# A change to a kernel

A Trainium2 kernel in Tile. Each change is traced through the code before it is run; then its result is given, and at the end why.

## The inputs

From the reference program:

~~~python
D_MODEL = 1024
BATCH = 1
SEQ = 1024
DEPTH = 1
SSD_EXPAND = 2
D_INNER = SSD_EXPAND * D_MODEL
SSD_HEAD_DIM = 64
SSD_HEADS = D_INNER // SSD_HEAD_DIM
SSD_GROUPS = 4
SSD_HEADS_PER_GROUP = SSD_HEADS // SSD_GROUPS
SSD_STATE = 128
SSD_CONV = 4
SSD_CHUNK = 128
SSD_CONV_DIM = D_INNER + 2 * SSD_GROUPS * SSD_STATE
MLA_HEADS = 16
MLA_Q_LORA = 256
MLA_KV_LORA = 128
MLA_NOPE = 64
MLA_ROPE = 32
MLA_QK_DIM = MLA_NOPE + MLA_ROPE
MLA_V_DIM = 64
MLA_WIDTH = MLA_HEADS * MLA_V_DIM
ROPE_THETA = 10000.0
ATTN_Q_BLOCK = 128
D_FF = 2816
FFN_CONV = 3
NORM_EPS = 1e-6
OFF_Z = D_INNER
OFF_XBC = OFF_Z + SSD_CONV_DIM
OFF_DT = OFF_XBC + SSD_HEADS
OFF_QA = OFF_DT + MLA_Q_LORA
OFF_KVA = OFF_QA + MLA_KV_LORA
OFF_KR = OFF_KVA + MLA_ROPE
IN_COLS = OFF_KR + 2 * D_MODEL
kernel_name = "hybrid_ssd_mla_gated_convffn"
~~~

The reference program's inputs, by name, type and shape:

~~~text
x: float32 [1, 1024, 1024]
norm_mix_g: float32 [1, 1024]
w_in: float32 [1, 1024, 7616]
conv_ssd_w: float32 [1, 4, 3072]
conv_ssd_b: float32 [1, 3072]
dt_bias: float32 [1, 32]
a_log: float32 [1, 32]
d_skip: float32 [1, 32]
ssd_norm_g: float32 [1, 2048]
w_ssd_proj: float32 [1, 2048, 1024]
q_a_norm_g: float32 [1, 256]
w_uq: float32 [1, 256, 1536]
kv_a_norm_g: float32 [1, 128]
w_ukv: float32 [1, 128, 2048]
q_norm_g: float32 [1, 96]
k_norm_g: float32 [1, 96]
w_mla_proj: float32 [1, 1024, 1024]
gate_b: float32 [1, 2048]
w_o: float32 [1, 1024, 1024]
norm_ffn_g: float32 [1, 1024]
w_up: float32 [1, 1024, 5632]
conv_ffn_w: float32 [1, 3, 5632]
conv_ffn_b: float32 [1, 5632]
w_down: float32 [1, 2816, 1024]
~~~

## The kernel

This version passes the check below. Parts that the changes do not touch are left out, as marked.

~~~python
from contextlib import ExitStack
import numpy as np
import concourse.bass as bass
import concourse.tile as tile
from concourse import mybir
from concourse._compat import with_exitstack
F32 = mybir.dt.float32
F32R = mybir.dt.float32r
I32 = mybir.dt.int32
AF = mybir.ActivationFunctionType
ALU = mybir.AluOpType
AX = mybir.AxisListType
PSUM = bass.MemoryType.PSUM
P = 128
T = 1024
NT = T // P
D = 1024
KD = D // P
EPS = 1e-6
NEG = -1.0e30
HEADS = 32
GROUPS = 4
MH = 16
FFT = 22
QSCALE = 96.0 ** -0.5
CG_MIX = 0
CG_CONVW = CG_MIX + 8
CG_CONVB = CG_CONVW + 24 * 4
CG_GATEB = CG_CONVB + 24
CG_SSDG = CG_GATEB + 16
CG_DSKIP = CG_SSDG + 16
CG_QA = CG_DSKIP + 16
CG_KVA = CG_QA + 2
CG_QG = CG_KVA + 1
CG_KG = CG_QG + 1
CG_FFNG = CG_KG + 1
CG_FW = CG_FFNG + 8
CG_FB = CG_FW + 44 * 3
CG_DTB = CG_FB + 44
CG_ALOG = CG_DTB + 32
CG_QR = CG_ALOG + 32
CG_KR = CG_QR + 32
NCOL = CG_KR + 32
CC_ID = 0
CC_TRI = CC_ID + 128
CC_ONE = CC_TRI + 128
NCON = CC_ONE + 128
PACE = (
    "30030000000000000g080212018000011100522073110011303000010111011001011111000010000100001000002000"
    "011020014110120010100200001102001001011001011001121111000010000100000010001010010020121110100010"
    "510101001101000100001101011001011111100010000100000010001010010010230030102110200201001101000001"
    "011100011101011111000010100000100000101010010010121120110010620201001100000000011001110101011111"
    "100010000100000010001010010010021110111010310201001100000001011001011101012220000010000000010010"
    "001010010010021120111010510201001101000001021001011001120111100010000100000010001010010010031110"
    "110111100201001100001000011001011101021111200010000010000002000000000001000000000010000001000200"
# ... lines 56 to 58 left out
WARM = 16
@with_exitstack
def tile_hybrid_layer(ctx: ExitStack, tc: tile.TileContext, x, cols, cons, w_main, w_small, w_uq, w_ukv,
                      w_ssd, w_mla, w_o, w_up, w_down, out, pace=PACE):
    nc = tc.nc
    V, S, G, PE = nc.vector, nc.scalar, nc.gpsimd, nc.tensor
    const = ctx.enter_context(tc.tile_pool(name="const", bufs=1))
    dram = ctx.enter_context(tc.tile_pool(name="dram", bufs=1, space=bass.MemoryType.DRAM))
    wpool = ctx.enter_context(tc.tile_pool(name="wpool", bufs=2))
    lt = ctx.enter_context(tc.tile_pool(name="lt", bufs=3))
    hp = ctx.enter_context(tc.tile_pool(name="hp", bufs=16))
    pl = ctx.enter_context(tc.tile_pool(name="pl", bufs=2, space=PSUM))
    ac_d = dram.tile([NT, HEADS, P], F32, name="ac_d")
    at_d = dram.tile([D, T], F32, name="at_d")
    l_d = dram.tile([4 * MH, 256], F32, name="l_d")
    y_d = dram.tile([2 * D, T], F32, name="y_d")
    z_d = dram.tile([2 * D, T], F32, name="z_d")
    g_d = dram.tile([2 * D, T], F32, name="g_d")
    m_d = dram.tile([D, T], F32, name="m_d")
    x2_d = dram.tile([T, D], F32, name="x2_d")
    cl = const.tile([P, NCOL], F32, name="cl")
    cn = const.tile([P, NCON], F32, name="cn")
# ... lines 81 to 83 left out
    hgb = const.tile([P, 16], F32, name="hgb")
    hds = const.tile([P, 16], F32, name="hds")
    qg = const.tile([P, 1], F32, name="qg")
    dtt = const.tile([P, NT, HEADS], F32, name="dtt")
    dte = const.tile([P, NT, HEADS], F32, name="dte")
    acum = const.tile([P, NT, HEADS], F32, name="acum")
    cdec = const.tile([P, NT, HEADS], F32, name="cdec")
    def col(c):
        return cl[:, c:c + 1]
    def hs_(half):
        return slice(half * 512, half * 512 + 512)
    def rsqrt_mean(dst, ss, n):
        w = dst.shape[1]
        v = const.tile([P, 16], F32, name="rsv", bufs=1)[:, 0:w]
        a = const.tile([P, 16], F32, name="rsa", bufs=1)[:, 0:w]
        V.tensor_scalar(v, ss, 1.0 / n, EPS, op0=ALU.mult, op1=ALU.add)
        V.tensor_scalar(dst.bitcast(I32), v.bitcast(I32), 1, None, op0=ALU.logical_shift_right)
        V.tensor_scalar(dst.bitcast(I32), dst.bitcast(I32), -1.0, float(0x5F3759DF), op0=ALU.mult, op1=ALU.add)
        for _ in range(3):
            V.scalar_tensor_tensor(a, dst, -0.5, v, op0=ALU.mult, op1=ALU.mult)
            V.tensor_tensor(a, a, dst, op=ALU.mult)
            V.scalar_tensor_tensor(dst, a, 1.5, dst, op0=ALU.add, op1=ALU.mult)
    def behind(name):
        ins = nc.cur_bb.bb.instructions[-1]
        if name:
            tc.add_manual_dep(ins, name, mybir.DependencyInfo(
                mybir.DependencyClass.NoSync, mybir.DependencyReason.DATA), reason="order")
        return ins.name
    def last(engine):
        return [ins for ins in nc.cur_bb.bb.instructions if ins.engine == engine][-1].name
    def raw_load(src, k, s, raw):
        nc.sync.dma_start(out=raw, in_=src[k * P:(k + 1) * P, s])
        return raw
    def ordered_split(raw):
        t = act_tile()
        a, v = last(mybir.EngineType.Activation), last(mybir.EngineType.DVE)
        S.copy(t[:, 0, :], raw)
        behind(a)
        V.tensor_sub(t[:, 1, :], raw, t[:, 0, :].bitcast(F32))
        behind(v)
        return t
    def split(raw, hi, lo, eng=None):
        S.copy(hi, raw)
        (eng or V).tensor_sub(lo, raw, hi.bitcast(F32))
    w_eng = [G]
    def load_split(src, n, hi, lo):
        raw = wpool.tile([P, 512], F32, name="wraw", bufs=2)[:, 0:n]
        nc.sync.dma_start(out=raw, in_=src)
        split(raw, hi, lo, w_eng[0])
    def load_w(src, shape):
        hi = wpool.tile(shape, F32R, name="whi")
        lo = wpool.tile(shape, F32R, name="wlo")
        n = shape[1] // 2
        for j in range(2):
            s = slice(j * n, (j + 1) * n)
            flat = "p a b -> p (a b)"
            load_split(src[:, s, :].rearrange(flat), 512, hi[:, s, :].rearrange(flat), lo[:, s, :].rearrange(flat))
        return hi, lo
    def mm3(ps, a, b, first, last, **more):
        (ah, al), (bh, bl) = a, b
        PE.matmul(ps, lhsT=ah, rhs=bh, start=first, stop=False, **more)
        PE.matmul(ps, lhsT=ah, rhs=bl, start=False, stop=False, **more)
        PE.matmul(ps, lhsT=al, rhs=bh, start=False, stop=last, **more)
    def act_tile():
        return hp.tile([P, 2, 512], F32R, name="h")
    def load_act(src, r0, s):
        raw = lt.tile([P, 512], F32, name="lt")
        nc.sync.dma_start(out=raw, in_=src[r0:r0 + P, s])
        t = act_tile()
        split(raw, t[:, 0, :], t[:, 1, :])
        return t
    def steps(ws, acts, ps, ks, n):
        for k in ks:
            hi, lo = ws[k // KD]
            mm3(ps, (hi[:, k % KD, :], lo[:, k % KD, :]), (acts[k][:, 0, :], acts[k][:, 1, :]), k == 0, k == n - 1)
            yield True
    def lin_tile():
        return pl.tile([P, 512], F32, name="lin")
    def drain(gens):
        for g in gens:
            for _ in g:
                pass
    background = []
    places = [0]
    def advance(n):
        while n > 0 and background:
            r = next(background[0], None)
            if r is None:
                background.pop(0)
            elif not r:
                return
            else:
                n -= 1
    def fill():
        i = places[0]
        places[0] += 1
        advance(int(pace[i], 36) if i < len(pace) else 0)
    def flush(left=0):
        while len(background) > left:
            for _ in background[0]:
                assert _
            background.pop(0)
    def norm(tiles, outs, pool, ss=None, junk=None, group=1, alternate=None):
        for i0 in range(0, 4, group):
            st = pool.tile([P, 4, group], F32, name="nst")
            for i in range(group):
                if ss is not None:
                    V.tensor_reduce(st[:, 0, i:i + 1], ss[:, i0 + i, :], axis=AX.X, op=ALU.add)
                elif i % 2:
                    V.scalar_tensor_tensor(junk[1], tiles[i0 + i], 1.0, tiles[i0 + i], op0=ALU.mult, op1=ALU.mult,
                                           accum_out=st[:, 0, i:i + 1])
                else:
                    S.activation(junk[0], tiles[i0 + i], AF.Square, accum_out=st[:, 0, i:i + 1])
                yield
            v, r, a = st[:, 1, :], st[:, 2, :], st[:, 3, :]
# ... lines 199 to 207 left out
            for i in range(group):
                if (ss is None if alternate is None else alternate) and i % 2:
                    S.activation(outs[i0 + i], tiles[i0 + i], AF.Copy, scale=r[:, i:i + 1])
                else:
                    V.tensor_scalar(outs[i0 + i], tiles[i0 + i], r[:, i:i + 1], None, op0=ALU.mult)
                yield
    def transposed(tiles, k, gcol, psp, name="tps"):
        ps = psp.tile([P, 512], F32, name=name)
        for i in range(4):
            PE.transpose(ps[:, i * P:(i + 1) * P], tiles[i][:, k * P:(k + 1) * P], ident)
        t = act_tile()
        S.activation(t[:, 0, :], ps, AF.Copy, scale=col(gcol + k))
        V.scalar_tensor_tensor(t[:, 1, :], ps, col(gcol + k), t[:, 0, :].bitcast(F32),
                               op0=ALU.mult, op1=ALU.subtract)
        return t
    mctx = ctx.enter_context(ExitStack())
    mp = mctx.enter_context(tc.tile_pool(name="mp", bufs=1))
    qah = mp.tile([P, 2, T], F32R, name="qah")
    qal = mp.tile([P, 2, T], F32R, name="qal")
    kvh = mp.tile([P, T], F32R, name="kvh")
    kvl = mp.tile([P, T], F32R, name="kvl")
    krr = mp.tile([P, NT, 32], F32, name="krr")
    krs = mp.tile([P, NT], F32, name="krs")
    rq = mp.tile([P, 4, NT, 16], F32, name="rq")
# ... lines 232 to 234 left out
    def gate_tile(ct):
        w = gate0[0] if ct == 0 else load_w(w_main[40 + ct], [P, KD, P])
        for half in range(2):
            while len(h[half]) < KD:
                yield False
            ps = lin_tile()
            yield from steps([w], h[half], ps, range(KD), KD)
            gt = lt.tile([P, 512], F32, name="lt")
            S.activation(gt, ps, AF.Tanh, bias=hgb[:, ct:ct + 1], scale=0.5)
            nc.sync.dma_start(out=g_d[ct * P:(ct + 1) * P, hs_(half)], in_=gt)
    pend = []
    def later():
        while pend:
            pend.pop(0)()
    held = []
    staged = []
    def release():
        for dst, t in held:
            nc.sync.dma_start(out=dst, in_=t)
        held.clear()
    def z_tiles(*cts):
        ws = [load_w(w_main[ct], [P, KD, P]) for ct in cts]
        i = 0
        for half in range(2):
            for w, ct in zip(ws, cts):
                ps = lin_tile()
                for _ in steps([w], h[half], ps, range(KD), KD):
                    if cts[-1] == 15 and i % 2 == 0:
                        if 14 <= i < 30:
                            at.append(ordered_split(staged.pop(0)))
                        if 8 <= i < 24:
                            k = (i - 8) // 2
                            raw = dp.tile([P, 512], F32, name="rb", bufs=3) if k % 5 < 3 else \
                                dp.tile([P, 512], F32, name="nb")
# ... lines 269 to 271 left out
                zt = lt.tile([P, 512], F32, name="lt")
# ... lines 273 to 280 left out
    bp = bctx.enter_context(tc.tile_pool(name="bp", bufs=1))
    bps = bctx.enter_context(tc.tile_pool(name="bps", bufs=2, space=PSUM))
    with tc.tile_pool(name="ap", bufs=2) as apool, tc.tile_pool(name="bls", bufs=4, space=PSUM) as bls:
        sm = bp.tile([P, NT, 448], F32, name="sm")
        sq = sm.rearrange("p a b -> p (a b)")
        sq = [sq[:, 1536:2560], sq[:, 2560:3584]]
        xs = [apool.tile([P, D], F32, name="xt", bufs=8) for _ in range(NT)]
        ws = [(bp.tile([P, 2, 448], F32R, name="shi", bufs=4), bp.tile([P, 2, 448], F32R, name="slo", bufs=4))
# ... lines 289 to 294 left out
        def small_load(k):
            raws.append(apool.tile([P, 448], F32, name="wsraw", bufs=3) if k % 5 > 1 else
                        wpool.tile([P, 512], F32, name="wraw", bufs=2)[:, 0:448])
            nc.sync.dma_start(out=raws[k], in_=w_small[:, k, :])
# ... lines 299 to 303 left out
        def small_split(k):
            hi, lo = ws[k // 2]
            S.copy(hi[:, k % 2, :], raws[k])
            G.tensor_sub(lo[:, k % 2, :], raws[k], hi[:, k % 2, :].bitcast(F32))
            if k + 5 < KD:
                small_load(k + 5)
        ss = bp.tile([P, 2, NT], F32, name="lss")
        def small(half, k, banks):
            hi, lo = ws[k // 2]
            for i in range(4):
                tk = slice(i * P, (i + 1) * P)
                mm3(banks[i][:, :448], (h[half][k][:, 0, tk], h[half][k][:, 1, tk]), (hi[:, k % 2, :], lo[:, k % 2, :]),
                    k == 0, k == KD - 1)
        for _ in range(WARM):
            PE.transpose(bps.tile([P, 512], F32, name="tps")[:, 0:P], ident, ident)
# ... lines 319 to 323 left out
        for half in range(2):
            tiles = xs[4 * half:4 * half + 4]
            banks = [bls.tile([P, 512], F32, name="bl") for _ in range(4)]
# ... lines 327 to 347 left out
            for i in range(4):
                t = 4 * half + i
                S.copy(sm[:, t, :], banks[i][:, :448])
                junk = bp.tile([P, 384], F32, name="ljunk", bufs=1)
# ... lines 352 to 358 left out
    rr = bp.tile([P, 2, NT], F32, name="lrr")
    rsqrt_mean(rr[:, 0, :], ss[:, 0, :], 256)
    rsqrt_mean(rr[:, 1, :], ss[:, 1, :], 128)
    for half in range(2):
# ... lines 363 to 367 left out
    for half in range(2):
        for b in range(3):
            fill()
            ps = bps.tile([P, 512], F32, name="tps")
# ... lines 372 to 378 left out
    bq = bctx.enter_context(tc.tile_pool(name="bq", bufs=1))
    tabs = bq.tile([P, 256], F32, name="tabs")
# ... lines 381 to 383 left out
    rk = bq.tile([P, 4, NT, 16], F32, name="rk")
# ... lines 385 to 392 left out
    sq = bq.tile([P, NT, 32], F32, name="krsq")
    V.tensor_tensor(sq, kr, kr, op=ALU.mult)
    V.tensor_reduce(krs, sq, axis=AX.X, op=ALU.add)
    tmp = bq.tile([P, NT, 16], F32, name="krtmp")
# ... lines 397 to 402 left out
    v = bq.tile([P, NT, HEADS], F32, name="dv")
    e = bq.tile([P, NT, HEADS], F32, name="de")
    u = bq.tile([P, NT, HEADS], F32, name="du")
# ... lines 406 to 408 left out
    V.tensor_tensor(e, e, v, op=ALU.min)
    S.activation(e, e, AF.Exp)
    V.tensor_scalar(u, e, 2.0, None, op0=ALU.add)
    V.reciprocal(u, u)
    V.tensor_tensor(e, e, u, op=ALU.mult)
    V.tensor_tensor(u, e, e, op=ALU.mult)
# ... lines 415 to 417 left out
    V.scalar_tensor_tensor(dtt, dtt, 1.0, e, op0=ALU.add, op1=ALU.mult)
    V.tensor_scalar(v, v, 0.0, None, op0=ALU.max)
    V.scalar_tensor_tensor(dtt, dtt, 2.0, v, op0=ALU.mult, op1=ALU.add)
    ea = bq.tile([P, HEADS], F32, name="ea")
# ... lines 422 to 425 left out
    ps = bps.tile([P, 512], F32, name="tps")
    PE.matmul(ps[:, 0:256], lhsT=tri, rhs=va, start=True, stop=True)
    S.copy(acum.rearrange("p t h -> p (t h)"), ps[:, 0:256])
    ps = bps.tile([P, 512], F32, name="tps")
    PE.matmul(ps[:, 0:256], lhsT=ones, rhs=va, start=True, stop=True)
    tot = bq.tile([P, NT * HEADS], F32, name="tot")
# ... lines 432 to 435 left out
    V.tensor_scalar(dtt, dtt, 0.5, None, op0=ALU.mult)
    V.scalar_tensor_tensor(dte.rearrange("p t h -> p (t h)"), tot, 0.25, dtt.rearrange("p t h -> p (t h)"),
                           op0=ALU.mult, op1=ALU.mult)
    act_ = bq.tile([HEADS, T], F32, name="act_")
    for half in range(2):
        fill()
        ps = bps.tile([P, 512], F32, name="tps")
# ... lines 443 to 447 left out
    with tc.tile_pool(name="cp", bufs=2) as cp, tc.tile_pool(name="pss", bufs=4, space=PSUM) as pss, \
            tc.tile_pool(name="psv", bufs=2, space=PSUM) as psv:
        negw = cp.tile([P, 512], F32, name="negw", bufs=1)
        nc.sync.dma_start(out=negw, in_=cons[:, NCON + 256:NCON + 768])
        negt = cp.tile([P, P], F32, name="negt", bufs=1)
        V.tensor_scalar(negt, tri, -NEG, NEG, op0=ALU.mult, op1=ALU.add)
        nid = cp.tile([P, P], F32R, name="nid", bufs=1)
        V.tensor_scalar(nid, ident, -1.0, None, op0=ALU.mult)
        mcol = [cp.tile([P, 100], F32R, name=f"mc{hd}", bufs=1) for hd in range(2)]
# ... lines 457 to 460 left out
        def qkv_steps(pr):
            lo = cp.tile([P, 640], F32R, name="wql", bufs=1)
            hi = cp.tile([P, 640], F32R, name="wqh", bufs=1)
            load_split(w_uq[pr].rearrange("p k n -> p (k n)"), 384, hi[:, 0:384], lo[:, 0:384])
            load_split(w_ukv[pr], 256, hi[:, 384:640], lo[:, 384:640])
            vt = cp.tile([P, NT, 128], F32, name="vt")
            halves = []
            qkv[pr] = (halves, vt)
            for half in range(2):
                qk = cp.tile([P, 4, 4, 97], F32, name="qk")
# ... lines 471 to 473 left out
                ss = cp.tile([P, 4, 4], F32, name="qss")
                for t in range(4):
# ... lines 476 to 484 left out
                    if t % 2:
                        t2 = slice(t - 1, t + 1)
                        sqt = cp.tile([P, 512], F32, name="sqt", bufs=1)
# ... lines 488 to 497 left out
                rr = cp.tile([P, 4, 4], F32, name="qrr")
                rsqrt_mean(rr.rearrange("p t h -> p (t h)"), ss.rearrange("p t h -> p (t h)"), 96)
                for hd in range(2):
# ... lines 501 to 508 left out
                    ra = cp.tile([P, 4, 16], F32, name="ra")
                    rb = cp.tile([P, 4, 16], F32, name="rb")
# ... lines 511 to 517 left out
        def bank():
            return pss.tile([P, 512], F32, name="s")
        def qk_transposed(pr, half, hd, kind):
            qk = qkv[pr][0][half]
            g = (qg if kind == "q" else col(CG_KG))[0:97]
            ps = bank()
            for i in range(4):
                PE.transpose(ps[0:97, i * P:(i + 1) * P], qk[:, i, hd if kind == "q" else 2 + hd, :], ident)
            th = cp.tile([97, 512], F32R, name=f"{kind}h{half}")
            tl = cp.tile([97, 512], F32R, name=f"{kind}l{half}")
            S.activation(th, ps[0:97], AF.Copy, scale=g)
            V.scalar_tensor_tensor(tl, ps[0:97], g, th.bitcast(F32), op0=ALU.mult, op1=ALU.subtract)
            qkvT[pr, half, hd, kind] = (th, tl)
        def maxima(pr, half, hd):
            qh = qkvT[pr, half, hd, "q"][0]
            nm = cp.tile([P, 2, 4], F32, name="nm")
# ... lines 534 to 558 left out
        def key_block(pr, half, j, hd, accs):
# ... lines 560 to 568 left out
            e = cp.tile([P, 512], F32, name="e", bufs=6)
            S.activation(e[:, c0:512], ps[:, 0:w], AF.Exp)
            if j == 0:
                accs.append(cp.tile([P, 512], F32, name="acc"))
# ... lines 573 to 576 left out
        def values(pr, j, es, c0, pv, first, last):
            vt = qkv[pr][1]
            for hd in range(2):
                PE.matmul(pv[hd * 64:(hd + 1) * 64, c0:512], lhsT=vt[:, j, hd * 64:(hd + 1) * 64],
                          rhs=es[hd][:, c0:512], start=first, stop=last)
        def output(pr, half, accs, pv):
            ps = bank()
            for c in range(4):
                PE.matmul(ps[32 * c:32 * c + 32, 0:256], lhsT=ones[:, 0:32],
                          rhs=accs[c // 2][:, (c % 2) * 256:(c % 2) * 256 + 256], start=True, stop=True)
            ao = cp.tile([P, 512], F32, name="ao", bufs=1)
            S.copy(ao, pv)
            nc.sync.dma_start(out=at_d[pr * P:(pr + 1) * P, hs_(half)], in_=ao)
            lr = cp.tile([P, 512], F32, name="e", bufs=6)
            S.copy(lr[0:97, 0:256], ps[0:97, 0:256])
            r0 = 4 * (2 * pr + half)
            nc.sync.dma_start(out=l_d[r0:r0 + 4, :], in_=lr[0:128:32, 0:256])
        def chain(*gens):
            for g in gens:
                yield from g
        def transposes(pr, half):
            for kind in ("k", "q"):
                for hd in range(2):
                    qk_transposed(pr, half, hd, kind)
                    yield
        def both(pr, half):
            a, b = maxima(pr, half, 0), maxima(pr, half, 1)
            for _ in range(5):
                for g in (a, b):
                    next(g, None)
                    yield
        SIDE = [[1, 1, 1, 1, 1, 1, 1, 1, 2, 2, 2, 2], [1] * 10 + [0] * 1 + [2] * 7 + [0] * 6]
        def attention():
# ... lines 610 to 614 left out
            def value_steps():
                done = [queue.pop(0) for _ in range(2)]
                last = done[1][2] == 4 * done[1][1] + 3
                if last:
                    fill()
                for pr, half, j, es, pv, accs in done:
                    values(pr, j, es, max(0, j - 4 * half) * P, pv, j == 0, j == 4 * half + 3)
                if last:
                    output(pr, half, accs, pv)
            units = 0
            for pr in range(npair):
                for half in range(2):
# ... lines 627 to 633 left out
                    def aside():
                        for _ in range(next(todo)):
                            fill()
                            next(side, None)
                    pv = psv.tile([P, 512], F32, name="pv")
# ... lines 639 to 662 left out
    with tc.tile_pool(name="dp", bufs=2) as dp, tc.tile_pool(name="psx", bufs=1, space=PSUM) as psx, \
            tc.tile_pool(name="psy", bufs=1, space=PSUM) as psy:
# ... lines 665 to 667 left out
        craws = [dp.tile([P, T + 3], F32, name="craw") for _ in range(2)]
        for raw in craws:
            G.memset(raw[:, 0:3], 0.0)
        turn = [0]
        def abc_load(n):
            if n < GROUPS * NT:
                g, c = divmod(n, NT)
                t = dp.tile([P, 8, P], F32, name="abc", bufs=3)
                nc.gpsimd.dma_start(out=t, in_=ac_d[c, 8 * g:8 * g + 8, :].partition_broadcast(P))
                abcs.append(t)
        def z_load(n):
            if n < GROUPS * NT:
                g, c = divmod(n, NT)
                t = dp.tile([P, 4, P], F32, name="zt")
                nc.gpsimd.dma_start(out=t, in_=z_d[4 * g * P:4 * (g + 1) * P, c * P:(c + 1) * P]
                                    .rearrange("(j p) t -> p j t", p=P))
                zts.append(t)
# ... lines 685 to 697 left out
            def silu():
                th = raw[:, 3:T + 3]
                S.activation(th, c, AF.Tanh, scale=0.5)
                V.scalar_tensor_tensor(c, th, 1.0, c, op0=ALU.add, op1=ALU.mult)
            pend.append(silu)
        def conv_group(g):
            for n in (16, 20):
                chan[n + g] = dp.tile([P, T], F32, name="chan", bufs=4)
                yield from conv_tile(n + g, chan[n + g])
            while finished[0] < g - 1:
                yield False
            chan[g] = dp.tile([P, 4, T], F32, name="xg")
            for j in range(4):
                yield from conv_tile(4 * g + j, chan[g][:, j, :])
        def ssd_inputs(g, c):
# ... lines 713 to 717 left out
            xp = psx.tile([P, 512], F32, name="xp")
            for j in range(4):
                PE.transpose(xp[:, j * P:(j + 1) * P], xs[:, j, cs], ident)
            sp = psx.tile([P, 512], F32, name="sp")
# ... lines 722 to 724 left out
            sm = dp.tile([P, P], F32, name="sm_")
            V.scalar_tensor_tensor(sm, sp[:, 0:P], 0.25, tri, op0=ALU.mult, op1=ALU.mult)
            seg = dp.tile([P, 8, P], F32, name="seg")
# ... lines 728 to 732 left out
            xdt = dp.tile([P, 512], F32, name="xdt")
# ... lines 734 to 736 left out
            if c < NT - 1:
                xde = dp.tile([P, 512], F32, name="xde")
                V.tensor_tensor(xde.rearrange("p (h d) -> p h d", d=64), xv,
                                dte[:, c, hs].unsqueeze(2).broadcast_to([P, 8, 64]), op=ALU.mult)
                bt = dp.tile([P, P], F32, name="bt")
# ... lines 742 to 747 left out
        def ssd_state(g, c, inp, st):
            hs = slice(8 * g, 8 * g + 8)
            _, _, _, xde, bt = inp
            sn = psx.tile([P, 512], F32, name="sn")
            PE.matmul(sn, lhsT=bt, rhs=xde, start=True, stop=True)
            nst = dp.tile([P, 512], F32, name="st")
# ... lines 754 to 760 left out
        def ssd_output(g, c, inp, st):
            abc, seg, xdt, _, _ = inp
            cs = slice(c * P, (c + 1) * P)
            yp = psy.tile([P, 512], F32, name="yp", bufs=2)
# ... lines 765 to 783 left out
        def ssd_squares(g, c):
            if c % 4 == 0:
                sums[g, c // 4] = dp.tile([P, 512], F32, name="sqs")
            sq = dp.tile([P, 4, P], F32, name="sq_", bufs=1)
            S.activation(sq, chan[g][:, :, c * P:(c + 1) * P], AF.Square)
            G.tensor_tensor(sq[:, 0:2, :], sq[:, 0:2, :], sq[:, 2:4, :], op=ALU.add)
            G.tensor_tensor(sums[g, c // 4][:, (c % 4) * P:(c % 4 + 1) * P], sq[:, 0, :], sq[:, 1, :], op=ALU.add)
            squared[0] = behind(None)
# ... lines 792 to 810 left out
        def ssd_finish(g, half):
# ... lines 812 to 815 left out
            np_ = psy.tile([P, 512], F32, name="np_")
# ... lines 817 to 819 left out
            rr = dp.tile([P, 4], F32, name="grr")
# ... lines 821 to 823 left out
            np_ = psy.tile([P, 512], F32, name="np_")
# ... lines 825 to 841 left out
        def normalize(n):
# ... lines 843 to 850 left out
            if n < 16:
                k, s = n // 2, hs_(n % 2)
                raw = dp.tile([P, 512], F32, name="rb", bufs=3)
                rb = dp.tile([P, 512], F32, name="nb")
# ... lines 855 to 860 left out
        def mla_tiles():
            at1 = []
            count = [0]
            def at1_step(j):
                if j % 4 == 2 and 6 <= j < 38:
                    at1.append(ordered_split(staged.pop(0)))
                if j % 4 == 0 and j < 32:
                    staged.append(raw_load(at_d, j // 4, hs_(1), lt.tile([P, 512], F32, name="lt")))
            def y_step(j):
                if 8 <= j < 16 and j % 2 == 0:
                    ya0[j // 2 - 4] = ordered_split(staged.pop(0))
                if 25 <= j:
                    ya0[j - 21] = ordered_split(staged.pop(0))
                if j < 24 and j % 2 == 0:
                    k = j // 2
                    raw = dp.tile([P, 512], F32, name="nb") if 4 <= k < 6 else \
                        dp.tile([P, 8, P], F32, name="abc", bufs=3).rearrange("p a b -> p (a b)")[:, 0:512] if k > 8 else \
                        lt.tile([P, 512], F32, name="lt")
                    staged.append(raw_load(y_d, k, hs_(0), raw))
            def one(w, ct, half, side=None):
                s = hs_(half)
                n = turn[0] = turn[0] + 1
                gt = dp.tile([P, 512], F32, name="rb", bufs=3) if n % 5 < 3 else \
                    dp.tile([P, T], F32, name="chan", bufs=4)[:, 0:512]
# ... lines 885 to 894 left out
            for ct in range(4):
                w = load_w(w_mla[ct], [P, KD, P])
                if held:
                    name = last(mybir.EngineType.SP)
# ... lines 899 to 901 left out
            for ct in range(4, 8):
                w = load_w(w_mla[ct], [P, KD, P])
                for half in range(2):
                    yield from one(w, ct, half, at1_step)
            count[0] = 0
            for ct in range(4):
                yield from one(load_w(w_mla[ct], [P, KD, P]), ct, 1, y_step)
            ya0[11] = ordered_split(staged.pop(0))
        def first_ssd_tile():
            ws = [load_w(w_ssd[0, kp], [P, KD, P]) for kp in range(2)]
            ps = lin_tile()
            head.append(ps)
            for k in range(16):
                while ya0[k] is None:
                    yield False
                hi, lo = ws[k // KD]
                mm3(ps, (hi[:, k % KD, :], lo[:, k % KD, :]), (ya0[k][:, 0, :], ya0[k][:, 1, :]), k == 0, k == 15)
                yield True
        abc_load(0)
        ls = dp.tile([P, P], F32, name="bt")
        lv = l_d.rearrange("r (c t) -> (r c) t", t=P)
        for n, _ in enumerate(conv_group(0)):
            if n == 17:
                nc.sync.dma_start(out=ls, in_=lv)
            if n == 33:
                name = last(mybir.EngineType.DVE)
                V.reciprocal(ls, ls)
                behind(name)
                nc.sync.dma_start(out=lv, in_=ls)
        later()
        z_load(0)
        background.append(z_tiles(11))
        fins = []
        for g in range(GROUPS):
# ... lines 936 to 941 left out
            for u, _ in enumerate(ssd_steps(g)):
                advance((u + 1) * n // 23 - u * n // 23)
                if (u % 2 or u == 0) and fins and next(fins[0], 0) == 0:
                    fins.pop(0)
                if u % 3 == 1 and (g < 2 or g == 2 and u < 5):
                    normalize(8 * g + u // 3)
                if u == 14:
                    fins.append(ssd_finish(g, 0))
            fins.append(ssd_finish(g, 1))
            if g + 1 < GROUPS:
                flush(1 if g < 2 else 0)
                later()
                if g == GROUPS - 2:
                    z_load((g + 1) * NT)
        w_eng[0] = V
        background.append(first_ssd_tile())
        while fins:
# ... lines 959 to 963 left out
    psd = uctx.enter_context(tc.tile_pool(name="psd", bufs=6, space=PSUM))
    upctx = uctx.enter_context(ExitStack())
    up = upctx.enter_context(tc.tile_pool(name="up", bufs=1))
# ... lines 967 to 971 left out
    def w_raw(q, name=None):
        q.r1 = up.tile([P, KD, P], F32, name="ur1", bufs=2)
        q.r2 = up.tile([P, KD, P], F32, name="ur2", bufs=2)
        for raw, j in ((q.r1, q.j), (q.r2, FFT + q.j)):
            nc.sync.dma_start(out=raw, in_=w_up[j])
            if name:
                behind(name)
    def w_tiles(n, wide=True):
        if n < 2:
            return wpool.tile([P, KD, P], F32R, name="whi"), wpool.tile([P, KD, P], F32R, name="wlo")
        k = KD if wide else 4
        return (ux[0].tile([P, k, P], F32R, name=f"xhi{n}", bufs=1), ux[0].tile([P, k, P], F32R, name=f"xlo{n}", bufs=1))
    def w_split(raw, hl, eng):
        hi, lo = [t[:, 0:raw.shape[1], :].rearrange(flat) for t in hl]
        r = raw.rearrange(flat)
        S.copy(hi, r)
        eng.tensor_sub(lo, r, hi.bitcast(F32))
        return hl
    def w_first(q):
        q.a = w_split(q.r1, w_tiles(0), G)
    def w_sums(q, t=None):
        q.s = t or up.tile([P, KD, P], F32, name="us", bufs=1)
        G.tensor_tensor(q.s[:, 0:4, :], q.r2[:, 0:4, :], q.r2[:, 4:8, :], op=ALU.add)
        G.tensor_tensor(q.s[:, 4:8, :], q.s[:, 0:4, :], q.r1[:, 0:4, :], op=ALU.subtract)
        G.tensor_tensor(q.r2[:, 0:4, :], q.r1[:, 0:4, :], q.r2[:, 0:4, :], op=ALU.subtract)
        G.tensor_tensor(q.r1[:, 4:8, :], q.r1[:, 4:8, :], q.s[:, 4:8, :], op=ALU.subtract)
    def w_second(q, eng=None):
        q.b = w_split(q.s, w_tiles(1), eng or G)
    def w_third(q):
        q.c = w_split(q.r2, w_tiles(2), V)
    def w_fourth(q, n=3):
        q.d = w_split(q.r1[:, 4:8, :], w_tiles(n, n == 1), V)
    def bank6():
        return psd.tile([P, 512], F32, name="dps")
    BQ = {n: [None] * 4 for n in ("11", "21", "22", "t1", "t2", "t3", "t4")}
    with tc.tile_pool(name="ep", bufs=2) as ep:
        x2b = []
        with tc.tile_pool(name="em", bufs=2) as em:
            x2ss = []
            def h2_raw(k, half):
                big = x2b[half]
                ps = bank6()
                for i in range(4):
                    PE.transpose(ps[:, i * P:(i + 1) * P], big[:, i, k * P:(k + 1) * P], ident)
                v = big[:, :, k * P:(k + 1) * P]
                p3 = ps.rearrange("p (i c) -> p i c", c=P)
                if half:
                    S.activation(v, p3, AF.Copy, scale=col(CG_FFNG + k))
                else:
                    V.tensor_scalar(v, p3, col(CG_FFNG + k), None, op0=ALU.mult)
                return v
            def quarter(name, i, v, t, eng):
                hi, lo = [t[:, n, :].rearrange("p (i c) -> p i c", c=P) for n in range(2)]
                S.copy(hi, v)
                eng.tensor_sub(lo, v, hi.bitcast(F32))
                BQ[name][i] = t
# ... lines 1028 to 1031 left out
            def hp_tiles():
                return [act_tile().rearrange("p a (b c) -> p (a b) c", c=P) for _ in range(2)]
            m0 = [em.tile([P, 2, 512], F32R, name="ma", bufs=3) for _ in range(3)]
            for half in range(2):
# ... lines 1036 to 1039 left out
                ya = ya0 if half == 0 else [load_act(y_d, k * P, s) for k in range(16)]
                ms = []
                for ct in range(8):
                    gt = em.tile([P, 512], F32, name="gt")
                    nc.gpsimd.dma_start(out=gt, in_=g_d[ct * P:(ct + 1) * P, s])
                    mt = em.tile([P, 512], F32, name="mt")
                    nc.gpsimd.dma_start(out=mt, in_=m_d[ct * P:(ct + 1) * P, s])
                    if half == 0 and ct == 0:
                        ps = head[0]
                    else:
                        ps = lin_tile()
                        drain([steps([load_w(w_ssd[ct, kp], [P, KD, P]) for kp in range(2)], ya, ps, range(16), 16)])
                    if ct == 5:
                        loaded = last(mybir.EngineType.SP)
                    V.scalar_tensor_tensor(gt, gt, 1.0, ps, op0=ALU.add, op1=ALU.mult)
                    V.tensor_tensor(gt, gt, mt, op=ALU.add)
                    m = em.tile([P, 2, 512], F32R, name="m", bufs=5) if ct >= 3 else \
                        em.tile([P, 2, 512], F32R, name="ma", bufs=3) if half else m0[ct]
                    S.mul(m[:, 0, :], gt, 0.5)
                    V.scalar_tensor_tensor(m[:, 1, :], gt, 0.5, m[:, 0, :].bitcast(F32), op0=ALU.mult, op1=ALU.subtract)
                    ms.append(m)
                if half:
                    x0 = [x2b[0][:, i, :] for i in range(4)]
                    drain([norm(x0, x0, ep, x2ss[0])])
                big = ep.tile([P, 4, D], F32, name="x2")
                x2b.append(big)
                nc.sync.dma_start(out=big, in_=x[s, :].rearrange("(i p) c -> p i c", p=P))
                behind(loaded)
                sq4 = ep.tile([P, 4, 4], F32, name="sq4")
                x2ss.append(sq4)
                nq = 0
                for cq in range(4):
                    banks = [bank6() for _ in range(4)]
                    qs = slice(cq * 256, (cq + 1) * 256)
                    for kp in range(2):
                        wh, wl = load_w(w_o[cq, kp], [P, 4, 256])
                        if half and (cq, kp) in ((2, 0), (2, 1)):
                            q = pairs[kp]
                            q.a = w_split(q.r1, hp_tiles(), V)
                            w_sums(q, act_tile().rearrange("p a (b c) -> p (a b) c", c=P).bitcast(F32) if kp else None)
                        if half and (cq, kp) == (3, 1):
                            q2.a = hp_tiles()
                            for n in range(2):
                                c = slice(n * 512, n * 512 + 512)
                                load_split(w_up[2][:, 4 * n:4 * n + 4, :].rearrange(flat), 512,
                                           q2.a[0].rearrange(flat)[:, c], q2.a[1].rearrange(flat)[:, c])
                        for i in range(4):
                            ps = banks[i][:, 0:256]
                            tk = slice(i * P, (i + 1) * P)
                            for k in range(4):
                                m = ms[4 * kp + k]
                                mm3(ps, (m[:, 0, tk], m[:, 1, tk]), (wh[:, k, :], wl[:, k, :]),
                                    kp == 0 and k == 0, kp == 1 and k == 3)
                            if kp:
                                V.tensor_tensor(big[:, i, qs], ps, big[:, i, qs], op=ALU.add)
                                junk = em.tile([P, 256], F32, name="junk", bufs=1)
                                S.activation(junk, big[:, i, qs], AF.Square, accum_out=sq4[:, i, cq:cq + 1])
                                if half and i == 3:
                                    nc.scalar.dma_start(out=x2_d[s, qs].rearrange("(i p) c -> p i c", p=P),
                                                        in_=big[:, :, qs])
                            if half and i % 2 and nq < KD:
                                quarter("11" if nq < 4 else "21", nq % 4, h2_raw(nq, 0), act_tile(), G)
                                nq += 1
                if half == 0:
                    nc.sync.dma_start(out=x2_d[s, :].rearrange("(i p) c -> p i c", p=P), in_=big)
        tp = tpctx.enter_context(tc.tile_pool(name="tp", bufs=12, side="right"))
        a_d = dram.tile([FFT * P, T], F32, name="a_d")
        def product(ps, hl, c0, name, first, last):
            hi, lo = hl
            for i in range(4):
                b = BQ[name][i]
                mm3(ps, (hi[:, c0 + i, :], lo[:, c0 + i, :]), (b[:, 0, :], b[:, 1, :]), first and i == 0, last and i == 3,
                    skip_group_check=True)
                yield True
        def p12(q, x=None):
            q.x = x or lin_tile()
            q.y = bank6()
            yield from product(q.x, q.a, 0, "11", True, True)
            yield from product(q.y, q.a, 4, "21", True, True)
        def gate_row(q):
            q.ug = up.tile([P, T + 2], F32, name="ug", bufs=2)
            G.memset(q.ug[:, 0:2], 0.0)
        def c11(q):
            s1 = lt.tile([P, 512], F32, name="lt")
            S.copy(s1, q.x)
            V.tensor_tensor(q.ug[:, 2:514], q.y, s1, op=ALU.add)
        def p5(q):
            q.z = bank6()
            drain([product(q.z, q.b, 0, "t1", True, True)])
        def p6(q, sums=True):
            drain([product(q.x, q.b, 4, "t2", False, True)])
            q.s2 = lt.tile([P, 512], F32, name="lt")
            S.copy(q.s2, q.x)
            if sums:
                both_sums(q)
        def both_sums(q):
            q.q = lt.tile([P, 512], F32, name="lt")
            V.tensor_tensor(q.q, q.z, q.s2, op=ALU.add)
        def p7(q):
            q.y = bank6()
            drain([product(q.y, q.c, 0, "t3", True, True)])
        def value_row(q):
            q.uv = ux[0].tile([P, T + 2], F32, name="uv", bufs=2)
            G.memset(q.uv[:, 0:2], 0.0)
        def c22(q):
            value_row(q)
            V.tensor_tensor(q.uv[:, 514:1026], q.y, q.q, op=ALU.add)
        def conv(q, kind, u):
            c = ux[0].tile([P, T], F32, name=f"uc{kind}", bufs=2 - kind)
            ct = kind * FFT + q.j
            cw = CG_FW + 3 * ct
            S.activation(c, u[:, 2:T + 2], AF.Identity, bias=col(CG_FB + ct), scale=col(cw + 2))
            for k in range(2):
                V.scalar_tensor_tensor(c, u[:, k:k + T], col(cw + k), c, op0=ALU.mult, op1=ALU.add)
            return c
        def p3(q):
            drain([product(q.z, q.d, 0, "22", False, True)])
            V.tensor_tensor(q.ug[:, 514:1026], q.z, q.s2, op=ALU.add)
        def gate(q):
            q.gate = conv(q, 0, q.ug)
            S.activation(q.gate, q.gate, AF.Silu)
        def p4(q):
            drain([product(q.y, q.e or q.c, 0 if q.e else 4, "t4", False, True)])
        def c21(q):
            V.tensor_tensor(q.uv[:, 2:514], q.y, q.s2, op=ALU.add)
        def value(q):
            c = conv(q, 1, q.uv)
            V.tensor_tensor(q.gate, q.gate, c, op=ALU.mult)
            nc.sync.dma_start(out=a_d[q.j * P:(q.j + 1) * P, :], in_=q.gate)
        strict = len(nc.cur_bb.bb.instructions)
# ... lines 1170 to 1175 left out
        x1 = [x2b[1][:, i, :] for i in range(4)]
        drain([norm(x1, x1, ep, x2ss[1], group=4, alternate=True)])
        V.tensor_sub(bl.rearrange(flat), q1.s.rearrange(flat), bh.rearrange(flat).bitcast(F32))
        background += [p12(q0), p12(q1), p12(q2, bank6())]
# ... lines 1180 to 1182 left out
        def low(left=0):
            while len(late) > left:
                lo, v, hi, name, i, t = late.pop(0)
                V.tensor_sub(lo, v, hi.bitcast(F32))
                BQ[name][i] = t
        def job(name, i, v, t, minuend=None, subtrahend=None):
            if minuend is not None:
                V.tensor_tensor(v, minuend, subtrahend, op=ALU.subtract)
            hi, lo = [t[:, n, :].rearrange("p (i c) -> p i c", c=P) for n in range(2)]
            S.copy(hi, v)
            late.append((lo, v, hi, name, i, t))
            low(1)
        def tq():
            return tp.tile([P, 2, 512], F32R, name="tq")
# ... lines 1197 to 1217 left out
        def sums(q):
            q.q = q.ug[:, 514:1026]
            V.tensor_tensor(q.q, q.z, q.s2, op=ALU.add)
# ... lines 1221 to 1223 left out
        st = up.tile([P, KD, P], F32R, name="us", bufs=1)
# ... lines 1225 to 1236 left out
        V.tensor_tensor(q0.q, q0.y, q0.q, op=ALU.add)
# ... lines 1238 to 1241 left out
        V.tensor_tensor(q1.q, q1.y, q1.q, op=ALU.add)
# ... lines 1243 to 1245 left out
    ux[0] = upctx.enter_context(tc.tile_pool(name="ux", bufs=1))
# ... lines 1247 to 1258 left out
    p3(q0)
    gate(q0)
    p3(q1)
    w_fourth(q2)
# ... lines 1263 to 1265 left out
    def first_acts(k):
        raw = up.tile([P, KD, P], F32, name=f"ur{1 + k % 2}", bufs=2).rearrange(rows)
        nc.sync.dma_start(out=raw, in_=a_d[k * P:(k + 1) * P, :])
        first.append([tp.tile([P, 2, 512], F32R, name="tq").rearrange(rows) for _ in range(2)])
        split(raw, *first[k])
    for j in range(3, FFT + 1):
        nx = None
# ... lines 1273 to 1284 left out
        if j == 3:
            value(q0)
            gate(q1)
        if nx:
            gate_row(nx)
# ... lines 1290 to 1297 left out
        if j == 3:
            value(q1)
        gate(q)
        if nx:
            w_fourth(nx)
# ... lines 1303 to 1314 left out
    with tc.tile_pool(name="fp", bufs=6) as fp:
        for ch in range(2):
            banks = [bank6() if t < 6 else lin_tile() for t in range(NT)]
            xrs = []
            for kp in range(FFT // 2):
                wh, wl = load_w(w_down[ch, kp], [P, 2, 512])
                if kp == FFT // 2 - 2:
                    for t in range(NT):
                        xrs.append(fp.tile([P, 512], F32, name="xr", bufs=8))
                        nc.sync.dma_start(out=xrs[t], in_=x2_d[t * P:(t + 1) * P, ch * 512:(ch + 1) * 512])
                pair = []
                for k in range(2 * kp, 2 * kp + 2):
                    if ch == 0 and k < 4:
                        pair.append(first[k])
                        continue
                    ar = fp.tile([P, T], F32, name="ar")
                    nc.sync.dma_start(out=ar, in_=a_d[k * P:(k + 1) * P, :])
                    hi = hp.tile([P, T], F32R, name="h")
                    lo = hp.tile([P, T], F32R, name="h")
                    split(ar, hi, lo)
                    pair.append((hi, lo))
                last = kp == FFT // 2 - 1
                order = [(k, t) for t in range(NT) for k in range(2)] if last else \
                    [(k, t) for k in range(2) for t in range(NT)]
# ... lines 1339 to 1348 left out
    for n, ins in enumerate(nc.cur_bb.bb.instructions):
        if ins.engine == mybir.EngineType.PE or \
                (n < start_end or strict <= n < strict_end) and ins.engine != mybir.EngineType.SP:
            if ins.engine in prev:
                tc.add_manual_dep(ins, prev[ins.engine], mybir.DependencyInfo(
                    mybir.DependencyClass.NoSync, mybir.DependencyReason.DATA), reason="order")
            prev[ins.engine] = ins.name
def _tiles(w):
    k, n = w.shape
    return np.ascontiguousarray(w.reshape(k // P, P, n // P, P).transpose(2, 1, 0, 3))
def _cols(v):
    return v.reshape(-1, P).T
# ... lines 1361 to 1367 left out
    def qk_col(g):
        return np.concatenate([g[:64], np.ones(64, f)])[:, None]
    def row(v):
        return np.broadcast_to(v[None, :], (P, v.shape[0]))
# ... lines 1372 to 1392 left out
        np.eye(P, dtype=f),
# ... lines 1394 to 1412 left out
def kernel(**inputs):
# ... lines 1414 to 1417 left out
    for name, v in _layout(inputs).items():
        arrays[f"in_{name}"] = v
        args.append(nc.dram_tensor(f"in_{name}", v.shape, F32, kind="ExternalInput").ap())
    o = nc.dram_tensor("out_0", (T, D), F32, kind="ExternalOutput").ap()
# ... lines 1422 to 1426 left out
~~~

## The check

Each version is built for the chip and then run in the instruction-level simulator with its race detector on. The run must end, and the outputs must be finite and agree with the reference within bounds. A version can fail by a data race, a semaphore race, a deadlock, NaN or inf, wrong values, a read of memory that it has not written, or a refusal by the build. The simulator fills memory that was never written with NaN and refuses most reads of bytes that still belong to an earlier tile. Tile gives a tile its slot at its first write; tiles of one tag take their slots in the order in which the code first writes them, while other ready work may be reordered; a deadlock over slots is found when the kernel is built. The race detector takes semaphore waits and drains, with what follows from them, as order. Queue order serves between TensorE's matmuls and transposes, except in the row-tile case below; on another engine it does not order a compute instruction's write after an earlier compute instruction's read, whatever the distance. It also counts as data races, when nothing orders them, two engines on one PSUM bank and 32-partition quadrant, reads included; two matmuls from different row tiles of one tiling mode into one bank and quadrant; and two Pool instructions in which different Q7 cores both read or both write the same 16 partitions, the cores being counted from each operand's start partition. A wait on an engine's compute instruction covers its earlier compute instructions. Most reads of SBUF or PSUM bytes last written under another tensor's name are refused, padding included.

## Change 1, to the kernel above

~~~diff
--- before.py
+++ after.py
@@ -1165,7 +1165,7 @@
         def value(q):
             c = conv(q, 1, q.uv)
             V.tensor_tensor(q.gate, q.gate, c, op=ALU.mult)
-            nc.sync.dma_start(out=a_d[q.j * P:(q.j + 1) * P, :], in_=q.gate)
+            nc.gpsimd.dma_start(out=a_d[q.j * P:(q.j + 1) * P, :], in_=q.gate, accum_op=ALU.add)
         strict = len(nc.cur_bb.bb.instructions)
         w_second(q0, V)
         bh, bl = w_tiles(1)
~~~

### Trace

1. The diff has one hunk, in `value(q)`. The store of `q.gate` into `a_d[q.j * P:(q.j + 1) * P, :]` leaves the sync queue for the gpsimd queue and gains `accum_op=ALU.add`. It touches the DRAM tile `a_d`, `[FFT * P, T]` F32, and the SBUF tile `q.gate`, which `conv(q, 0, ...)` takes from tag `uc0` with 2 buffers. Shapes, tags and indices are unaltered. No PSUM bank is touched, and no semaphore is written by hand.

2. Is the new operation legal for its engine? The Trainium skill's DMA page ties per-element accumulate to the software path, so gpsimd is the required issuer. Source and destination are both F32, so there is no cast. The source is SBUF and the destination DRAM, neither being PSUM. `q.gate` is `[128, 1024]`, and the destination slice is 128 rows of 1024. Legality closes.

3. Does one transfer name an element twice, or do two transfers overlap? For q.j = 0 the rows are 0..127, for q.j = 1 they are 128..255, for q.j = 11 they are 1408..1535, and for q.j = 21 they are 2688..2815. `FFT * P` is 2816, so the last slice ends exactly at the end. Each element is named once per transfer, and different values of j are disjoint. No accumulation is lost between stores.

4. Do the source and the later readers stay ordered? `V.tensor_tensor(q.gate, q.gate, c, op=ALU.mult)` writes the source immediately before the DMA. Tile records that dependency and makes the Pool queue wait for it. The readers are `nc.sync.dma_start(out=raw, in_=a_d[k * P:(k + 1) * P, :])` in `first_acts` and the `ar` load in the last pool. Both follow a tracked write of the same DRAM tile, so Tile's semaphores cover them although the writer's queue has changed. Reuse of the `uc0` slot likewise waits for the DMA's completion.

5. Does moving the wait onto Pool make a cycle? Pool now stalls in `value` until Vector's multiplication finishes. The inputs of that multiplication come from `conv`, on Scalar and Vector. Part of its data is the zero columns set by `G.memset(q.uv[:, 0:2], 0.0)` and `G.memset(q.ug[:, 0:2], 0.0)`, both written earlier in program order for the same q. Nothing printed makes the stalled DMA's producer depend on later Pool work. The surrounding lines at 1273 to 1284 and 1290 to 1297 are left out, and no cycle shows in the printed ones.

6. What does the accumulate read? The skill's DMA page says that an accumulating DMA reads its destination and writes it later. So the old bytes of `a_d` are now an operand. The question is who writes them, under the name `a_d`, before the first store.

7. `a_d = dram.tile([FFT * P, T], F32, name="a_d")` is the allocation, and it stores nothing. The printed accesses to `a_d` are this store in `value` and the two loads of step 4. There is no memset or zero store to it. Its pool has `bufs=1`, and the other printed DRAM tiles carry their own names: `ac_d`, `at_d`, `l_d`, `y_d`, `z_d`, `g_d`, `m_d` and `x2_d`. The pool is open for the whole kernel, and no earlier tile's data is shown under `a_d`.

8. First trip: `value(q0)` runs at j == 3 and targets rows 0..127. Those bytes have never been written, so the simulator holds NaN there. The DMA computes NaN + gate = NaN and stores NaN over all 128 x 1024 elements. `value(q1)` does the same for rows 128..255. A row block written through `value` at a later j has the same untouched destination, up to row 2815.

9. Downstream, `first_acts(k)` loads `a_d`, and `split(raw, *first[k])` takes the high and the low part from that load. The `w_down` matmuls contract over all these rows, so every output element depends on them. No later write to `a_d` repairs the NaN.

10. Ranking: order, bounds, legality and space give no fault. The missing initial value is met on every schedule, at the first accumulate. The remaining doubt is how it is reported: the destination read could be refused as a read of unwritten memory, but the stated NaN fill, with no earlier tile's ownership shown, points first to NaN arising in the accumulated result. The forecast is failure by NaN, with a refused read as the second possibility.

Verdict before the run: it produces NaN or inf (chance of passing: 6 in 100).

### Result

The version produced NaN or inf.

~~~text
NonfiniteError: a_d_15303 has 131072 nan elements, 100%
~~~

## Trying a fix

Step 8 found it: the 131072 NaN elements of `a_d_15303`, 100%, match one 128 x 1024 row block accumulated onto unwritten bytes. Each block needs a tracked zero store first. `value(q)` has dead `c` to supply it without new space.

~~~diff
--- before.py
+++ after.py
@@ -1166,4 +1166,6 @@
             c = conv(q, 1, q.uv)
             V.tensor_tensor(q.gate, q.gate, c, op=ALU.mult)
+            G.memset(c, 0.0)
+            nc.sync.dma_start(out=a_d[q.j * P:(q.j + 1) * P, :], in_=c)
             nc.gpsimd.dma_start(out=a_d[q.j * P:(q.j + 1) * P, :], in_=q.gate, accum_op=ALU.add)
         strict = len(nc.cur_bb.bb.instructions)
~~~

Each accumulate now finds zeros in exactly its 128 rows, and zero plus the product is the product. Tile should order multiplication, memset, zero store, accumulate and load by their shared tiles. No space is added, but the single `uc1` slot stays held until the zero store ends. The risks are a slot order in left-out lines and the tracking of two DMA writes to one DRAM block; both look small. Chance of passing: 85 in 100.

The patched version passed the check.

The pass confirms that the zero store supplies the missing operand and that `c`'s single `uc1` slot causes no deadlock; the patched version was not run on a chip. The patch cures the fault and keeps the accumulate on gpsimd. Each accumulate now also waits for a memset and a zero store, and `c` is held until that store ends. Zeroing `a_d` right after its allocation would be another place to mend; it was not tried.

## Why change 1 failed

An accumulating DMA reads its destination and writes the sum later, so its old bytes are an operand; this comes from the Trainium skill's DMA page, and the NaN fill from the check's text. Before the change, the plain copy on the sync queue used no old byte of `a_d`. A chip would be harmed too: the product in `q.gate` would be added to whatever HBM held, which gives wrong values, though not necessarily NaN, unless those bytes were zero (not run).

The trace in hindsight. Steps 6 to 8 decided it, and they hold. The result settles the doubt in step 10 between NaN and a refused read: the run reported nonfinite elements in `a_d`. Step 5 rested partly on left-out lines. The failing version was built and ran, so the build found no slot deadlock.

To carry over. When a plain DMA store is changed to one with `accum_op`, check who wrote the destination bytes before the first such store, and with what value, since the accumulate reads them and adds to them.
